# A change to a kernel

A Trainium2 kernel in raw Bass. Each change is traced through the code before it is run; then its result is given, and at the end why.

## The inputs

From the reference program:

~~~python
D_MODEL = 1024
BATCH = 1
SEQ = 512
DEPTH = 1
HEAD_DIM = 64
N_HEADS_NSA = 8
N_KV_NSA = 2
GROUP_NSA = N_HEADS_NSA // N_KV_NSA
N_HEADS_DIL = 8
ROPE_THETA = 500000.0
ROPE_DIM = HEAD_DIM // 4
CMP_BLOCK = 32
CMP_STRIDE = 16
CMP_HIDDEN = 256
SLC_BLOCK = 64
SLC_TOPK = 16
WIN_NSA = 512
DIL_CONFIGS = ((128, 1), (512, 4), (2048, 16))
BAND_BLOCK = 128
SLC_CHUNK = 64
N_EXPERTS = 32
TOP_K = 4
D_FF = D_MODEL
SWIGLU_LIMIT = 7.0
SWIGLU_ALPHA = 1.702
RMS_EPS = 1e-6
NEG_INF = -1e30
FORCE_SCORE = 1e9
Q_NSA = N_HEADS_NSA * HEAD_DIM
KV_NSA = N_KV_NSA * HEAD_DIM
Q_DIL = N_HEADS_DIL * HEAD_DIM
MIX_WIDTH = Q_NSA + Q_DIL
IN_WIDTHS = (Q_NSA, KV_NSA, KV_NSA, KV_NSA, KV_NSA, KV_NSA, KV_NSA, 3 * N_HEADS_NSA, Q_DIL, Q_DIL, Q_DIL)
IN_WIDTH = sum(IN_WIDTHS)
IN_SPLITS = tuple(int(s) for s in np.cumsum(IN_WIDTHS)[:-1])
SCALE = HEAD_DIM ** -0.5
kernel_name = "hybrid_nsa_dilated_moe_layer"
_drawn_inputs = setup_inputs
def setup_inputs(seed: int = 0) -> dict:
    key = jax.random.key(seed)
    ks = jax.random.split(key, 26)
    f32 = jnp.float32
    L = DEPTH
    def nrm(k, shape, scale):
        return jax.random.normal(k, shape, f32) * scale
    def gain(k, shape):
        return 1.0 + 0.05 * jax.random.normal(k, shape, f32)
    start = jax.random.randint(ks[2], (BATCH, 1), 0, 2048, jnp.int32)
    return {
        "x": nrm(ks[0], (BATCH, SEQ, D_MODEL), 1.0),
        "c": nrm(ks[1], (BATCH, D_MODEL), 1.0),
        "positions": start + jnp.arange(SEQ, dtype=jnp.int32)[None, :],
        "w_ada": nrm(ks[3], (L, D_MODEL, 6 * D_MODEL), D_MODEL ** -0.5),
        "b_ada": nrm(ks[4], (L, 6 * D_MODEL), 0.02),
        "g_pre_mix": gain(ks[5], (L, D_MODEL)),
        "g_post_mix": gain(ks[6], (L, D_MODEL)),
        "g_pre_ffn": gain(ks[7], (L, D_MODEL)),
        "g_post_ffn": gain(ks[8], (L, D_MODEL)),
        "w_in": nrm(ks[9], (L, D_MODEL, IN_WIDTH), D_MODEL ** -0.5),
        "cmp_pos": nrm(ks[10], (L, CMP_BLOCK, HEAD_DIM), 0.1),
        "w_cmp_k1": nrm(ks[11], (L, CMP_BLOCK * HEAD_DIM, CMP_HIDDEN), (CMP_BLOCK * HEAD_DIM) ** -0.5),
        "w_cmp_k2": nrm(ks[12], (L, CMP_HIDDEN, HEAD_DIM), CMP_HIDDEN ** -0.5),
        "w_cmp_v1": nrm(ks[13], (L, CMP_BLOCK * HEAD_DIM, CMP_HIDDEN), (CMP_BLOCK * HEAD_DIM) ** -0.5),
        "w_cmp_v2": nrm(ks[14], (L, CMP_HIDDEN, HEAD_DIM), CMP_HIDDEN ** -0.5),
        "g_out_nsa": gain(ks[15], (L, Q_NSA)),
        "g_out_dil": gain(ks[16], (L, Q_DIL)),
        "w_o": nrm(ks[17], (L, MIX_WIDTH, D_MODEL), MIX_WIDTH ** -0.5),
        "w_router": nrm(ks[18], (L, D_MODEL, N_EXPERTS), D_MODEL ** -0.5),
        "b_router": nrm(ks[19], (L, N_EXPERTS), 0.01),
        "w_up": nrm(ks[20], (L, N_EXPERTS, D_MODEL, 2 * D_FF), D_MODEL ** -0.5),
        "b_up": nrm(ks[21], (L, N_EXPERTS, 2 * D_FF), 0.02),
        "w_down": nrm(ks[22], (L, N_EXPERTS, D_FF, D_MODEL), D_FF ** -0.5),
        "b_down": nrm(ks[23], (L, N_EXPERTS, D_MODEL), 0.02),
    }
def setup_inputs(seed=0):
    import zlib
    import numpy as np
    out = dict(_drawn_inputs(seed))
    spreads = {}
    factors = {'b_up': 6.024, 'b_down': 8.0}
    for name, (base, spread) in spreads.items():
        noise = np.random.default_rng([zlib.crc32(name.encode()), seed]).standard_normal(out[name].shape)
        drawn = base * np.exp(spread * noise) if base else spread * noise
        out[name] = __import__('jax').numpy.asarray(drawn.astype(out[name].dtype))
    for name, factor in factors.items():
        out[name] = (out[name] * factor).astype(out[name].dtype)
    return out
~~~

## The kernel

This version passes the check below. Parts that the changes do not touch are left out, as marked.

~~~python
from contextlib import ExitStack
import numpy as np
import concourse.bass as bass
from concourse import mybir
ALU = mybir.AluOpType
ACT = mybir.ActivationFunctionType
AX = mybir.AxisListType
F32 = mybir.dt.float32
BF16 = mybir.dt.bfloat16
I32 = mybir.dt.int32
U32 = mybir.dt.uint32
P = 128
SEQ = 512
D = 1024
NT = SEQ // P
KT = D // P
HD = 64
N_EXP = 32
TOP_K = 4
DFF = 1024
EPS = 1e-6
NEG = -1e30
SLOTS = 32
TILE = 4096
LIMIT = 7.0
ALPHA = 1.702
N_SLC, N_WIN, N_DIL = 0, 1, 2
MAGIC = 12582912.0
MAX_CH = 104
N_CYC = 10
N_PART = 4 * N_CYC + 2
C_ID, C_QUART, C_SEL4, C_KEEP = 0, 128, 129, 130
C_TRI, C_MB, C_MULT, C_CM, C_CV, C_US, C_INVF = 130, 258, 770, 1282, 1410, 1538, 1666
C_PCOL, C_TOK, C_KEYC, C_THIRD, C_ORD, C_SPLIT, C_KEYR, C_I96, C_LESS, C_ALL = 1675, 1676, 1677, 1678, 1679, 1680, 1681, 1713, 1818, 1820
def part_of_ranks():
    rank_at = [27, 24, 10, 5, 30, 14, 4, 21, 16, 1, 20, 13, 8, 26, 9, 2, 23, 11, 7, 19, 17, 0, 22, 15, 6, 28, 12, 3, 29, 18, 25]
    lead = rank_at[0]
    rank_at = [1, 0] + [r + 2 if r < lead else r + 1 for r in rank_at[1:]]
    start, split = np.zeros(N_EXP), np.zeros(N_EXP)
    for x, rank in enumerate(rank_at):
        cycle, n = divmod(x - 1, 3)
        start[rank] = 4 * cycle + (1, 2, 4)[n] if x else 0
        split[rank] = x > 0 and n == 0 and cycle < N_CYC
    return start, split
def shape_constants():
    t = np.zeros((P, C_ALL), np.float32)
    p = np.arange(P)
    q = np.arange(P)
    t[:, C_ID:C_ID + P] = np.eye(P)
    t[:, C_TRI:C_TRI + P] = np.where(q[None] <= p[:, None], 0.0, NEG)
    for blk in range(NT):
        dist = (NT - 1 - blk) * P + p[:, None] - q[None]
        mult = (dist >= 0) * ((dist <= 128).astype(int) + (dist % 4 == 0) + (dist % 16 == 0))
        t[:, C_MULT + blk * P:C_MULT + (blk + 1) * P] = mult
        t[:, C_MB + blk * P:C_MB + (blk + 1) * P] = np.where(mult > 0, 0.0, NEG)
    for i in range(NT):
        c = np.arange(32)
        ok = (c[None] * 16 + 31 <= (i * P + p)[:, None]) & (c[None] < 31)
        t[:, C_CV + 32 * i:C_CV + 32 * (i + 1)] = ok
        t[:, C_CM + 32 * i:C_CM + 32 * (i + 1)] = np.where(ok, 0.0, NEG)
    t[:, C_US:C_US + P] = p[:, None] < q[None]
    t[:, C_THIRD] = p // 3
    t[:, C_INVF:C_INVF + 8] = (np.float32(500000.0) ** (-np.arange(8, dtype=np.float32) / np.float32(8)))[None]
    t[::32, C_SEL4] = 1.0
    t[:, C_PCOL] = p
    t[:, C_TOK] = 4 * (P - p)
    first = np.where(np.arange(N_EXP) < 1, 65536.0, np.where(np.arange(N_EXP) < 2, 32768.0, 0.0))
    t[:, C_KEYR:C_KEYR + N_EXP] = (first - np.arange(N_EXP))[None]
    t[0:N_EXP, C_KEYC] = first - np.arange(N_EXP)
    t[:, C_I96:C_I96 + MAX_CH + 1] = np.arange(MAX_CH + 1)[None]
    t[0:N_EXP, C_ORD], t[0:N_EXP, C_SPLIT] = part_of_ranks()
    t[:, C_LESS], t[:, C_LESS + 1] = -0.5, 0.25
    t[0, C_LESS], t[0, C_LESS + 1] = -0.75, 0.6
    quarter = p // SLOTS
    t[:, C_QUART] = 4 * SEQ + quarter
    return t
def hybrid_layer(nc, a, out):
    x_d, c_d, pos_d = a["x"][0], a["c"], a["positions"]
    w_ada = a["w_ada"][0].rearrange("(p j) n -> p j n", j=KT)
    w_in = a["w_in"][0].rearrange("(kt p) n -> p kt n", p=P)
# ... lines 81 to 86 stand in the diff
    x2_d = nc.dram_tensor("x2_rows", (SEQ, D), F32).ap()
    acc_d = nc.dram_tensor("token_sums", (SEQ, D), F32).ap()
    bias_d = nc.dram_tensor("bias_parts", (N_EXP, 36, D // 4), BF16).ap()
    halves = acc_d.rearrange("s (h n) -> (s h) n", h=2)
    gbf_d = nc.dram_tensor("gain_row", (P, D), F32).ap()
    mod_d = nc.dram_tensor("mod_rows", (2, D), F32).ap()
    with ExitStack() as ctx:
        W_ALL = 53200
        arena = ctx.enter_context(nc.sbuf_tensor("arena", [P, W_ALL], F32))
        ps = ctx.enter_context(nc.psum_tensor("ps", [P, 8, 512], F32))
        def sem(name):
            return ctx.enter_context(nc.semaphore(name))
        def take(at, *shape, parts=P, dt=F32):
            n = int(np.prod(shape))
            v = arena[0:parts, at:at + (n if dt in (F32, I32, U32) else n // 2)]
            if dt != F32:
                v = v.bitcast(dt)
            if len(shape) > 1:
                names = "abcd"[:len(shape)]
                v = v.rearrange(f"p ({' '.join(names)}) -> p {' '.join(names)}",
                                **{k: s for k, s in zip(names[1:], shape[1:])})
            return v
        def bc(ap, axis, n):
            v = ap.unsqueeze(axis)
            shape = list(v.shape)
            shape[axis] = n
            return v.broadcast_to(shape)
        tiles = [[take((6 * (1 - par) + n) * TILE, *((2, 2 * D) if n < 4 else (4, D))) for n in range(6)]
                 for par in range(2)]
        PRE_AT, KEEP_AT = 10 * TILE, 12 * TILE
        stage = [take(0, NT, 512), take(2048, NT, 512)]
        xn = take(0, NT, D)
        cvec, ctmp = take(0, KT), take(KT, 3, KT)
        kdup = take(4096, NT, 6, 2, HD)
        ring = [take(8192, 4096), take(12288, 4096), take(20480, 4096)]
        qraw, qrot, qdil, kdil = [take(16384 + 2048 * n, 4, SEQ) for n in range(4)]
        kslc, kwin = take(24576, 2, SEQ), take(25600, 2, SEQ)
        kc = take(26624, 4, SEQ)
        blk = take(30720, 16, 4, 32)
        hT = take(32768, KT, SEQ)
        xs = take(36864, NT, D)
        gel_u, gel_t, gel_e = take(26624, 256), take(26880, 256), take(27136, 256)
        hidT, hidv = take(27392, 2, P), take(27648, 2, 2, 4, 32)
        p_cmp = take(16384, NT, 256)
        osq = take(4096, KT, SEQ)
        probs = take(26624, 4, 2, SEQ)
        oT = hT
        pcT = take(17408, 2, NT, P)
        w2k, w2v = take(7168, 2, 2, HD), take(7424, 2, HD)
        wv_half = [take(28672, 8, 256), take(4096, 8, 256)]
        bias_f = take(4096, 3 * D // 4)
        bias_b = take(26624, 3, 3 * D // 4, dt=BF16)
        gbf = take(6144, D)
        cur = [KEEP_AT]
        def put(*shape, parts=P, dt=F32):
            n = int(np.prod(shape))
            v = take(cur[0], *shape, parts=parts, dt=dt)
            cur[0] += n if dt in (F32, I32, U32) else (n + 1) // 2
            return v
        ck = put(C_KEEP)
        ident = ck[:, C_ID:C_ID + P]
        bsel = put(3, 4, SLOTS, dt=BF16)
        ab2 = put(16)
        ctab = put(3 * N_PART + 1, parts=1, dt=I32)
        fin = put(20)
        c_act = fin[:, 0:KT]
        biasw = put(4, D // 4, dt=BF16)
        gidx_all, gk = put(MAX_CH, dt=I32), put(NT, TOP_K)
        idxg, idxs, idxf = put(1, dt=I32), put(1, parts=SLOTS, dt=I32), put(1, dt=I32)
        MOE_AT = cur[0]
        xg_in, turned = put(256), put(KT, SLOTS)
        xgT = put(KT, SLOTS)
        sw_g, sw_s, act = put(2, P), put(2, P), put(2, P)
        actT = put(2, 4, SLOTS)
        repl = act.rearrange("p y n -> p (y n)").bitcast(BF16).rearrange("p (i n) -> p i n", n=P)
        in_chunk = take(cur[0], 16, MAX_CH, dt=BF16)
        row_all = take(cur[0] + 8 * MAX_CH, MAX_CH, parts=SLOTS, dt=I32)
        ybuf = put(D)[SLOTS:2 * SLOTS, :]
        gate_all = put(MAX_CH)
        in_slot = sw_g.rearrange("p y n -> p (y n)").bitcast(BF16).rearrange("p (n s) -> p n s", s=SLOTS)
# ... lines 167 to 189 left out
        ROUTE_AT = PRE_AT + TILE
# ... lines 191 to 236 left out
        FIN_AT = 0 * TILE
        acc_in, gained_y = take(FIN_AT, NT, D), take(FIN_AT + TILE, NT, D)
        result, squared = take(FIN_AT + 2 * TILE, NT, D), take(FIN_AT + 3 * TILE, D)
        x2fin, gbf_fin = take(FIN_AT + 4 * TILE, NT, D), take(FIN_AT + 5 * TILE, D)
# ... lines 241 to 245 left out
        at_ring = {item: n for n, (item, slot) in enumerate(RING)}
        IN_COLS = [(0, 512), (512, 1024), (1024, 1304), (1304, 1816), (1816, 2328), (2328, 2840)]
        def ring_view(n):
            (kind, m), slot = RING[n]
            v = ring[slot]
# ... lines 251 to 296 left out
        diag_ready, diag_ps, wo_ps, x2_ready, x2_out, xn2_out, logit_ps, mask_ready, count_ps, ctab_ready = [
            sem(n) for n in ("diag_ready", "diag_ps", "wo_ps", "x2_ready", "x2_out", "xn2_out", "logit_ps",
                             "mask_ready", "count_ps", "ctab_ready")]
        gx_in, gx_out = sem("gx_in"), sem("gx_out")
        tile_in = [[sem(f"tile_in{par}{n}") for n in range(6)] for par in range(2)]
        tile_used = [sem(f"tile_used{n}") for n in range(6)]
# ... lines 303 to 343 left out
        def _(sp):
# ... lines 345 to 357 left out
                sp.dma_start(posi[:, :], pos_d.rearrange("a (i p) -> p (a i)", p=P),
                             allow_slow_non_contiguous=True).then_inc(pos_in, 16)
            def load_rows():
                by_place = a["b_ada"][:, 3 * D:5 * D].rearrange("l (z p j) -> p (l z) j", z=2, p=P)
                sp.dma_start(vp[:, 0:2, :], by_place, allow_slow_non_contiguous=True).then_inc(wr_in, 16)
                sp.dma_start(vp[:, 2, :], a["g_pre_ffn"].rearrange("l (p j) -> p (l j)", p=P),
                             allow_slow_non_contiguous=True).then_inc(wr_in, 16)
                sp.dma_start(brow[:, :], a["b_router"].broadcast_to([P, 32])).then_inc(wr_in, 16)
            def slot_used(n):
                kind, m = RING[n][0]
                done, count = {"ada": (ada_ps if m < PE_ADA else row_sb, ADA_AT.get(m, 0) + 1), "in": (pj_ps, NT * (m + 1)), "c1": (hid_u, 1),
                               "wo": (wo_ps, 2 * (2 * NT - 1 + m))}[kind]
                sp.wait_ge(done, count)
            for n, ((kind, m), slot) in enumerate(RING):
                if before_in_slot(n):
                    slot_used(before_in_slot(n)[-1])
                if kind == "ada":
                    src = w_ada[:, :, m * 512:(m + 1) * 512]
                elif kind == "in":
                    src = w_in[:, :, IN_COLS[m][0]:IN_COLS[m][1]]
                elif kind == "c1":
                    src = w_c1[0]
                else:
                    src = w_o[:, :, m * 512:(m + 1) * 512]
                sp.dma_start(ring_view(n), src).then_inc(ring_in[slot], 16)
                if (kind, m) == ("ada", 3):
                    load_table()
                if (kind, m) == ("in", 1):
                    load_rows()
                    for dup in range(2):
                        sp.dma_start(w2k[:, :, dup, :], a["w_cmp_k2"][0].rearrange("(j p) d -> p j d", p=P))\
                          .then_inc(wr_in, 16)
                    sp.dma_start(w2v[:, :, :], a["w_cmp_v2"][0].rearrange("(j p) d -> p j d", p=P)).then_inc(wr_in, 16)
                    sp.dma_start(wr[:, :, :], a["w_router"][0].rearrange("(p k) e -> p k e", p=P)).then_inc(wr_in, 16)
                if (kind, m) == ("in", 5):
                    sp.wait_ge(gb_sb, 2)
                    sp.dma_start(gbf_d, gbf).then_inc(gbf_out, 16)
                if (kind, m) == ("ada", 9):
                    sp.wait_ge(bias_out, 96)
                    sp.dma_start(wv_half[0], w_c1[1][:, 0:8, :]).then_inc(wv_in, 16)
                if (kind, m) == ("ada", 10):
                    sp.wait_ge(tg_ps, at_group[("dup", 5)] + 1)
                    sp.dma_start(wv_half[1], w_c1[1][:, 8:16, :]).then_inc(wv_in, 16)
            def load_tile(n, par, e):
                part = w_up[n] if n < 4 else w_dn[n - 4]
                src = part[:, bass.ds(e, 1)] if not isinstance(e, int) else part[:, e:e + 1]
                sp.dma_start(take((6 * (1 - par) + n) * TILE, TILE), src.rearrange("p e n -> p (e n)"))\
                  .then_inc(tile_in[par][n], 16)
            def load_bias(b4, e):
                src = bias_d[bass.ds(e, 1)] if not isinstance(e, int) else bias_d[e:e + 1]
                sp.dma_start(biasw[0:36, b4, :], src.rearrange("e r n -> (e r) n")).then_inc(biasw_in[b4], 16)
            sp.wait_ge(bconst, BCONST)
            fill = halves.rearrange("(r p) n -> p r n", p=P)
            for half in range(2):
                sp.dma_start(fill[:, 4 * half:4 * half + 4], bc(zero, 1, 4)).then_inc(filled, 16)
            sp.wait_ge(osum_ps, 1)
            load_tile(0, 1, 1)
            load_tile(1, 1, 1)
            load_tile(4, 1, 1)
            load_tile(5, 1, 1)
            for i in range(NT):
                sp.wait_ge(x2_ready, i + 1)
                sp.dma_start(x2_d[i * P:(i + 1) * P, :], xs[:, i, :]).then_inc(x2_out, 16)
                sp.wait_ge(xn_ready, NT + i + 1)
                if i:
                    sp.wait_ge(xn2_out, 16 * i)
                sp.dma_start(xn2_d[4 * i * P:4 * (i + 1) * P, :].rearrange("(p h) n -> p (h n)", h=4), yrow[i % 2])\
                  .then_inc(xn2_out, 16)
                if i == 0:
                    load_tile(0, 0, 0)
                    load_tile(1, 0, 0)
                if i == NT - 2:
                    slot_used(at_ring[("wo", 0)])
                    load_tile(2, 1, 1)
                    slot_used(at_ring[("wo", 1)])
                    load_tile(3, 1, 1)
            def of_place(table, q, lo, hi):
                return sp.value_load(ctab[0:1, bass.ds(q + table, 1)] if not isinstance(q, int)
                                     else ctab[0:1, q + table:q + table + 1], min_val=lo, max_val=hi)
            sp.wait_ge(bias_out, 96)
# ... lines 438 to 448 stand in the diff
            sp.wait_ge(ctab_ready, 1)
            sp.wait_ge(idx_ready, 2)
            sp.wait_ge(gate_ready, 3)
            load_tile(5, 0, 0)
            def load_expert(q, done, par, slot):
                e = of_place(ORD, q, 0, N_EXP - 1)
# ... lines 455 to 461 stand in the diff
                    load_tile(n, par, e)
            with sp.Fori(0, N_CYC) as cyc:
                load_expert(cyc * 4 + 2, cyc * 4 + 1, 1, 1)
                load_expert(cyc * 4 + 4, cyc * 4 + 3, 1, 3)
                load_expert(cyc * 4 + 5, cyc * 4 + 4, 0, 0)
            sp.wait_ge(gbf_out, 16)
            total = of_place(FIRST, N_PART, N_PART, MAX_CH - 3)
            sp.wait_ge(tile_used[5], of_place(FIRST, N_PART - 1, N_PART - 1, MAX_CH - 4))
            sp.dma_start(gbf_fin, gbf_d).then_inc(x2_back, 16)
            sp.dma_start(x2fin, x2_d.rearrange("(i p) n -> p i n", p=P)).then_inc(x2_back, 16)
            sp.wait_ge(written, total * 16 + FILLED)
            for i in range(NT):
                sp.dma_start(acc_in[:, i, :], acc_d[P * i:P * (i + 1)])\
                  .then_inc(fin_in[i], 16)
            for i in range(NT):
                sp.wait_ge(fin_dve, i + 1)
                sp.dma_start(out[i * P:(i + 1) * P, :], result[:, i, :]).then_inc(out_done, 16)
            sp.wait_ge(out_done, 16 * NT)
        @block.gpsimd
        def _(pool):
            pool.wait_ge(ring_in[0], 32)
            pool.dma_start(bias_f[:, 0:512], a["b_up"][0].rearrange("e (h n) -> (e h) n", h=4)).then_inc(bias_in, 16)
            pool.dma_start(bias_f[:, 512:768], a["b_down"][0].rearrange("e (h n) -> (e h) n", h=4)).then_inc(bias_in, 16)
            pool.memset(onesb, 1.0).then_inc(bconst, 1)
            pool.memset(ones_f, 1.0).then_inc(bconst, 1)
            pool.memset(biasw, 0.0).then_inc(bconst, 1)
            pool.memset(zero, 0.0).then_inc(bconst, 1)
            pool.wait_ge(bias_in, 32)
            pool.wait_ge(ev_dve, 4)
            for part in range(3):
                split = bias_b[:, part, :]
                pool.tensor_copy(split, bias_f).then_inc(bias_split, 1)
                pool.wait_ge(bias_split, 2 * part + 1)
                if part < 2:
                    pool.tensor_tensor(bias_f, bias_f, split, ALU.subtract).then_inc(bias_split, 1)
                    pool.wait_ge(bias_split, 2 * part + 2)
            for part in range(3):
                up_rows = bass.AP(bias_d.tensor, bias_d.offset + part * 256,
                                  [[36 * 256, N_EXP], [6 * 256, 4], [3 * 256, 2], [1, 256]])
                down_rows = bass.AP(bias_d.tensor, bias_d.offset + (24 + part) * 256,
                                    [[36 * 256, N_EXP], [3 * 256, 4], [1, 256]])
                pool.dma_start(up_rows, bias_b[:, part, 0:512]).then_inc(bias_out, 16)
                pool.dma_start(down_rows, bias_b[:, part, 512:768]).then_inc(bias_out, 16)
            pool.wait_ge(pos_in, 32)
            pool.wait_ge(consts_in, 16)
            pool.tensor_copy(identb, ident).then_inc(bconst, 1)
            for dst, at, n in ((trib, C_TRI, P), (usb, C_US, P), (mb_b, C_MB, 512), (cm_b, C_CM, P),
                               (expb[:, 0:1], C_PCOL, 1)):
                pool.tensor_copy(dst, const(at, n)).then_inc(bconst, 1)
            pool.tensor_copy(ordb[:, 0:32], const(C_ORD, 1).broadcast_to([P, 32])).then_inc(bconst, 1)
            pool.tensor_copy(ordb[:, 32:33], const(C_SPLIT, 1)).then_inc(bconst, 1)
            pool.tensor_scalar(tokb[:, :, 0], const(C_TOK, 1).broadcast_to([P, NT]), -1.0, None, ALU.mult)\
                .then_inc(bconst, 1)
            for i in range(NT):
                pool.memset(tokb[:, i, 1:2], -4.0 * P * (NT - 1 - i)).then_inc(bconst, 1)
            pool.tensor_scalar(bsel.rearrange("p y g s -> p (y g) s"), bc(const(C_I96, 12), 2, SLOTS),
                               const(C_THIRD, 1), None, ALU.is_equal).then_inc(bconst, 1)
            pool.wait_ge(bias_out, 96)
            pool.memset(blk[:, :, :, 31:32], 0.0).then_inc(blk_zero, 1)
            def add_squares(pr):
                if pr % 4:
                    dst = osq[:, pr // 4 * 4, :]
                    pool.wait_ge(o_sq, pr + 1)
                    pool.tensor_tensor(dst, dst, osq[:, pr, :], ALU.add).then_inc(sq_added, 1)
                    pool.wait_ge(sq_added, pr - pr // 4)
            for u, (ty, pr, rows) in enumerate(units):
                pool.wait_ge(scl_ready, u + 1)
                for n, (i, at) in enumerate(rows):
                    pb = probs[:, u % 4, 1, span(i, at)]
                    ins = pool.tensor_scalar(pb, pb, scl[:, u % 4, 2 * n + 1:2 * n + 2], None, ALU.mult)
                ins.then_inc(scaled_pool, 1)
                if u - 4 in pair_last:
                    add_squares(pair_last[u - 4])
            add_squares(6)
            add_squares(7)
            pool.wait_ge(pv_done, UNITS)
            for i in range(NT):
                pool.tensor_scalar(repl[0:32, i].rearrange("p (g s) -> p g s", g=4), bc(ident[0:32, 0:32], 1, 4),
                                   4.0 * P * (NT - i) if i else 1.0, None, ALU.mult).then_inc(repl_ready, 1)
            pool.memset(xg_in, 0.0).then_inc(rows_zero, 1)
            pool.tensor_copy(idxs, const(C_PCOL, 1)[0:SLOTS]).then_inc(row_idx_moved, 1)
            pool.wait_ge(rows_zero, 1)
            pool.wait_ge(row_idx_moved, 1)
            def scatter(sums, rows):
                pool.indirect_dma_start(sums, bass.IndirectOffsetOnAxis(idxs, 0), rows, None,
# ... lines 547 to 550 left out
            def gather(rows):
                pool.indirect_dma_start(xg_in, None, xn2_d, bass.IndirectOffsetOnAxis(rows, 0),
# ... lines 553 to 563 left out
            def add_rows(c):
                pool.wait_ge(written, c * 16 + FILLED)
                pool.sem_inc(turn, 1)
                pool.tensor_copy(idxs, row_all[:, bass.ds(c, 1)]).then_inc(row_idx_moved, 1)
# ... lines 568 to 573 left out
            with pool.Fori(0, total) as c:
                pool.wait_ge(gathered, c * 16 + 48)
                pool.sem_inc(turn, 1)
                pool.tensor_copy(idxg, gidx_all[:, bass.ds(c + 3, 1)]).then_inc(idx_moved, 1)
# ... lines 578 to 583 left out
        def _(act_e):
# ... lines 585 to 740 left out
            with act_e.Fori(0, total) as c:
# ... lines 742 to 744 left out
                act_e.wait_ge(tile_used[5], c + 1)
                act_e.wait_ge(written, c * 16 + FILLED)
                act_e.sem_inc(act_turn, 1)
                for g in range(4):
                    rows = slice(SLOTS * g, SLOTS * (g + 1))
                    ins = act_e.activation(ybuf[:, 256 * g:256 * (g + 1)], ps[rows, 5, 0:256], ACT.Copy,
                                           scale=gate_all[rows, bass.ds(c, 1)])
# ... lines 752 to 766 left out
        def _(v):
# ... lines 768 to 928 left out
            for q in range(4):
                src = bass.AP(kc.tensor, kc.offset + q * SEQ, [[kc.ap[0][0], P], [2, 16], [16, 31]])
# ... lines 931 to 1062 left out
            v.wait_ge(logit_ps, 1)
# ... lines 1064 to 1071 left out
            def route(i):
                v.wait_ge(logit_ps, i + 2)
# ... lines 1074 to 1212 left out
            with v.Fori(0, total) as c:
# ... lines 1214 to 1238 left out
                v.wait_ge(tile_used[3], c + 1)
# ... lines 1240 to 1280 left out
        def _(pe):
# ... lines 1282 to 1312 left out
            def turn_tiles(part):
                for kt in part:
# ... lines 1315 to 1558 left out
            ins.then_inc(logit_ps, 1)
# ... lines 1560 to 1570 left out
            def logits(i):
# ... lines 1572 to 1576 left out
                ins.then_inc(logit_ps, 1)
# ... lines 1578 to 1581 left out
            pe.wait_ge(o_ev, 8)
            wo = [arrived(("wo", n)) for n in range(2)]
            for i in range(NT):
                for n in range(2):
                    t = 2 * i + n
                    for grp in range(2):
                        if t >= 2:
                            pe.wait_ge((y_nsa, y_sum)[grp], t - 1)
                        for j in range(4):
                            kt = grp * 4 + j
                            ins = pe.matmul(ps[:, t % 2 * 2 + grp, :], oT[:, kt, i * P:(i + 1) * P], wo[n][:, kt, :],
                                            start=(j == 0), stop=(j == 3))
                        ins.then_inc(wo_ps, 1)
                        if t == 0 and grp == 0:
                            square_sums()
                    if i:
                        (turn_x2, logits)[n](i - 1)
            pe.wait_ge(y_nsa, 2 * NT - 1)
            keep_warm(5)
            turn_x2(NT - 1)
            keep_warm(2)
            logits(NT - 1)
            keep_warm(4)
            pe.wait_ge(mask_ready, NT)
            for i in range(NT):
                for j in range(i + 1):
                    pe.matmul(ps[:, 5, 32 * i:32 * (i + 1)], usb if j == i else onesb, maskb[:, j, :],
                              start=(j == 0), stop=(j == i))
            for i in range(NT):
                pe.matmul(ps[:, 6, 0:32], onesb, maskb[:, i, :], start=(i == 0), stop=(i == NT - 1))
            for i in range(NT):
                ins = pe.matmul(ps[0:32, 6, 32:33], maskb[:, i, :], onesb[:, 0:1], start=(i == 0), stop=(i == NT - 1))
            ins.then_inc(count_ps, 1)
            pe.wait_ge(order_sb, FIRST_IN)
            for i in range(NT):
                for g in range(4):
                    ins = pe.matmul(ps[SLOTS * g:SLOTS * (g + 1), 1, 0:2], first_slot[:, i, :], tokb[:, i, :],
                                    start=(i == 0), stop=(i == NT - 1))
            ins.then_inc(order_ps, 1)
            pe.wait_ge(order_sb, ABOVE)
            pe.matmul(ps[0:32, 7, 0:32], onesb[0:32, 0:32], above, start=True, stop=True).then_inc(order_ps, 1)
            pe.wait_ge(order_sb, AT_RANK)
            pe.matmul(ps[0:32, 7, 64:66], at_rank, ordb[0:32, 31:33], start=True, stop=True)
            pe.matmul(ps[0:32, 7, 32:64], ordb[0:32, 0:32], at_rank, start=True, stop=True).then_inc(order_ps, 1)
            pe.wait_ge(order_sb, LATER)
            pe.matmul(ps[:, 7, 96:128], n_b[0], later, start=True, stop=False)
            pe.matmul(ps[:, 7, 96:128], n_b[1], later2, start=False, stop=True)
            pe.matmul(ps[:, 7, 128:160], n_b[0], next1, start=True, stop=True)
            pe.matmul(ps[:, 7, 160:192], n_b[0], identb[0:32, 0:32], start=True, stop=True).then_inc(order_ps, 1)
            pe.wait_ge(order_sb, TABLES)
            pe.matmul(ps[0:1, 4, ORD:ORD + N_PART], expb[0:32, 0:1], at_pos[0], start=True, stop=True)
            for n in range(2):
                pe.matmul(ps[0:1, 4, NCH:NCH + N_PART], n_b[n][:, 0:1], at_pos[n], start=(n == 0), stop=(n == 1))
            for n in range(2):
                ins = pe.matmul(ps[0:1, 4, FIRST:FIRST + N_PART + 1], n_b[n][:, 0:1], before_pos[n][:, 0:N_PART + 1],
                                start=(n == 0), stop=(n == 1))
            ins.then_inc(order_ps, 1)
            keep_warm(8)
            pe.wait_ge(pick_ready, 1)
            for i in range(1, NT):
                for k in range(TOP_K):
                    n = TOP_K * (i - 1) + k
                    pe.matmul(ps[0:32, 3, MAX_CH * i:MAX_CH * (i + 1)], in_slot[:, n, :], in_chunk[:, n, :],
                              start=(k == 0), stop=(k == TOP_K - 1))
            pe.wait_ge(pick_ready, 2)
            for n in range(16):
                ins = pe.matmul(ps[0:32, 3, 0:MAX_CH], in_slot[:, n, :], tok_chunk[:, n, :], start=(n == 0), stop=(n == 15))
            ins.then_inc(pick_ps, 1)
            keep_warm(1)
            pe.wait_ge(picked_sb, 1)
            pe.wait_ge(repl_ready, NT)
            for i in range(NT):
                ins = pe.matmul(ps[:, 2, 0:MAX_CH], repl[0:32, i, :], picked[:, i, :], start=(i == 0),
                                stop=(i == NT - 1))
            ins.then_inc(spread_ps, 1)
            for m in range(3):
                pe.wait_ge(gate_ready, m + 1)
                for n in range(16):
                    ins = pe.matmul(ps[0:32, 6, 0:MAX_CH], in_slot_gate[m][:, n, :], in_chunk[:, n, :],
                                    start=(m == 0 and n == 0), stop=(m == 2 and n == 15))
# ... lines 1662 to 1668 stand in the diff
                chunks = of_part(NCH, 1, 16)
                first = of_part(FIRST, 0, MAX_CH)
                with pe.Fori(0, chunks) as j:
                    c = first + j
                    def out_of(bank, g):
                        return ps[SLOTS * g:SLOTS * (g + 1), bank, 0:256]
# ... lines 1675 to 1681 stand in the diff
                                ins = pe.matmul(out_of(y, g), xgT[:, 2 * n + k, :],
                                                tiles[par][n][:, k, at:at + 256],
                                                start=(n == 0 and k == 0), stop=False)
                        if y:
                            ins.then_inc(tile_used[n], 1)
                        if n == 3:
                            pe.wait_ge(biasw_in[slot], bias_loads)
                            for g in range(4):
                                ins = pe.matmul(out_of(y, g), bsel[:, y, g, :], biasw[:, slot, :],
                                                start=False, stop=True)
                            ins.then_inc(up_ps[y], 1)
                    pe.wait_ge(y_ready, c + 1)
                    for g in range(4):
                        pe.matmul(out_of(5, g), bsel[:, 2, g, :], biasw[:, slot, :], start=True, stop=False)
                    for y in range(2):
                        pe.wait_ge(actT_ready[y], c + 1)
                        pe.wait_ge(tile_in[par][4 + y], loads)
                        for k in range(4):
                            for g in range(4):
                                ins = pe.matmul(out_of(5, g), actT[:, y, k, :],
# ... lines 1702 to 1715 stand in the diff
def kernel(**inputs):
    import concourse.bacc as _bacc
    from concourse.bass_utils import run_bass_kernel_spmd as _run
    nc = _bacc.Bacc("TRN2", target_bir_lowering=False, num_devices=1)
    arrays, args = {}, {}
    for name in _INS:
        arr = np.ascontiguousarray(inputs[name])
        arrays[f"in_{name}"] = arr
        args[name] = nc.dram_tensor(f"in_{name}", arr.shape, mybir.dt.from_np(arr.dtype), kind="ExternalInput").ap()
    out = nc.dram_tensor("out_y", (SEQ, D), F32, kind="ExternalOutput").ap()
    hybrid_layer(nc, args, out)
    r = _run(nc, [arrays], core_ids=[0])
    return np.asarray(r.results[0]["out_y"]).reshape(1, SEQ, D)
~~~

## The check

Each version is built for the chip and then run in the instruction-level simulator with its race detector on. The run must end, and the outputs must be finite and agree with the reference within bounds. A version can fail by a data race, a semaphore race, a deadlock, NaN or inf, wrong values, a read of memory that it has not written, or a refusal by the build. The simulator fills memory that was never written with NaN and refuses most reads of bytes that still belong to an earlier tile.

## Change 1, to the kernel above

~~~diff
--- before.py
+++ after.py
@@ -81,6 +81,7 @@
     w_o = a["w_o"][0].rearrange("(kt p) n -> p kt n", p=P)
     w_c1 = [a[n][0].rearrange("(m p) n -> p m n", p=P) for n in ("w_cmp_k1", "w_cmp_v1")]
     w_up = a["w_up"][0].rearrange("e (p z j) n -> z p e (j n)", p=P, z=4)
+    w_up2 = a["w_up"][0].rearrange("e (p z j) n -> z p e (j n)", p=P, z=2)
     w_dn = a["w_down"][0].rearrange("e (y p g) n -> y p e (g n)", p=P, y=2)
     consts = nc.inline_tensor(shape_constants(), name="shape_table").ap()
     xn2_d = nc.dram_tensor("xn2_rows", (4 * SEQ, D // 4), F32).ap()
@@ -438,11 +439,11 @@
             sp.wait_ge(bconst, BCONST)
             load_bias(2, 1)
             load_bias(0, 0)
+            sp.wait_ge(logit_ps, NT + 1)
+            load_tile(2, 0, 0)
             sp.wait_ge(tile_tr, TILE_2 + 2 * NT)
             sp.wait_ge(x2_out, 16 * NT)
             load_tile(3, 0, 0)
-            sp.wait_ge(logit_ps, NT + 1)
-            load_tile(2, 0, 0)
             sp.wait_ge(xn2_out, 16 * NT)
             sp.wait_ge(mask_ready, NT)
             load_tile(4, 0, 0)
@@ -455,7 +456,14 @@
                 used = of_place(FIRST, done, 1, MAX_CH)
                 if par:
                     load_bias(slot, e)
-                for n in range(6):
+                for n in (0, 1):
+                    sp.wait_ge(tile_used[n], used)
+                    load_tile(n, par, e)
+                sp.wait_ge(tile_used[2], used)
+                sp.wait_ge(tile_used[3], used)
+                sp.dma_start(take((6 * (1 - par) + 2) * TILE, 2 * TILE), w_up2[1][:, bass.ds(e, 1)].rearrange("p e n -> p (e n)"))\
+                  .then_inc(tile_in[par][3], 16)
+                for n in (4, 5):
                     sp.wait_ge(tile_used[n], used)
                     if not par and n == 4:
                         load_bias(slot, e)
@@ -1662,7 +1670,7 @@
             ins.then_inc(gate_ps, 1)
             pe.wait_ge(idx_ready, 1)
             pe.wait_ge(ctab_ready, 1)
-            def part(q, par, slot, loads, bias_loads):
+            def part(q, par, slot, loads, bias_loads, with_third):
                 def of_part(table, lo, hi):
                     at = ctab[0:1, q + table:q + table + 1] if isinstance(q, int) else ctab[0:1, bass.ds(q + table, 1)]
                     return pe.value_load(at, min_val=lo, max_val=hi)
@@ -1675,7 +1683,7 @@
                     pe.wait_ge(xgT_ready, c + 1)
                     for y, n in UP_ORDER:
                         if y == 0:
-                            pe.wait_ge(tile_in[par][n], loads)
+                            pe.wait_ge(tile_in[par][3 if n == 2 and with_third else n], loads)
                         for k in range(2):
                             for g in range(4):
                                 at = y * D + 256 * g
@@ -1702,14 +1710,14 @@
                                                 tiles[par][4 + y][:, k, 256 * g:256 * (g + 1)],
                                                 start=False, stop=(y == 1 and k == 3))
                         ins.then_inc(tile_used[4 + y], 1)
-            part(0, 1, 2, 16, 16)
-            part(1, 0, 0, 16, 16)
+            part(0, 1, 2, 16, 16, False)
+            part(1, 0, 0, 16, 16, False)
             pe_only = bass.OrderedEngineSet([pe.engine])
             with nc.Fori(0, N_CYC, engines=pe_only, hint_back_edge=True) as cyc:
-                part(cyc * 4 + 2, 1, 1, cyc * 32 + 32, cyc * 16 + 16)
-                part(cyc * 4 + 3, 0, 0, cyc * 16 + 16, cyc * 16 + 16)
-                part(cyc * 4 + 4, 1, 3, cyc * 32 + 48, cyc * 16 + 16)
-                part(cyc * 4 + 5, 0, 0, cyc * 16 + 32, cyc * 16 + 32)
+                part(cyc * 4 + 2, 1, 1, cyc * 32 + 32, cyc * 16 + 16, True)
+                part(cyc * 4 + 3, 0, 0, cyc * 16 + 16, cyc * 16 + 16, True)
+                part(cyc * 4 + 4, 1, 3, cyc * 32 + 48, cyc * 16 + 16, True)
+                part(cyc * 4 + 5, 0, 0, cyc * 16 + 32, cyc * 16 + 32, True)
 _INS = ["x", "c", "positions", "w_ada", "b_ada", "g_pre_mix", "g_post_mix", "g_pre_ffn", "g_post_ffn", "w_in",
         "cmp_pos", "w_cmp_k1", "w_cmp_k2", "w_cmp_v1", "w_cmp_v2", "g_out_nsa", "g_out_dil", "w_o", "w_router",
         "b_router", "w_up", "b_up", "w_down", "b_down"]
~~~

### Trace

1. Hunks in order.
 - `w_up2`: a second view of `w_up` with z=2.
 - SP prologue: `wait_ge(logit_ps, NT + 1)` and `load_tile(2, 0, 0)` move ahead of the `tile_tr` and `x2_out` waits and `load_tile(3, 0, 0)`.
 - `load_expert`: tiles 0 and 1 as before; tiles 2 and 3 become one DMA after waits on `tile_used[2]` and `tile_used[3]`, incrementing `tile_in[par][3]`; tiles 4 and 5 keep their loop.
 - PE `part`: new parameter `with_third`.
 - PE wait: for n == 2, `tile_in[par][3]` replaces `tile_in[par][2]` when the flag is set.
 - Calls: False for parts 0 and 1, True for the four parts in the loop.

2. Do the fused source bytes match? `w_up` has z=4, so 1024 = 128·4·2 and row = 8p + 2z + j. Tile 2 holds rows 8p+4 and 8p+5; tile 3 holds 8p+6 and 8p+7. `w_up2` has z=2, j=4 and row = 8p + 4z + j, so `w_up2[1]` gives rows 8p+4 to 8p+7, each with 2048 columns. That is 8192 elements per partition in the order tile 2 then tile 3. `(j n)` has steps 2048 and 1, so it merges into one contiguous run. The contents match.

3. Does the destination match? `take((6 * (1 - par) + 2) * TILE, 2 * TILE)` covers, for par 1, columns 8192 to 16384, the slots of n=2 and n=3. For par 0 it covers 32768 to 40960, again n=2 and n=3. `tiles[par][n]` starts at `(6 * (1 - par) + n) * TILE` with shape (2, 2048), so tile 3 begins exactly 4096 after tile 2. Both sides are [128, 8192]: `[:, bass.ds(e, 1)]` gives (p, 1, 8192) and the rearrange flattens it. Each partition is a 32 KiB run, and 128 such runs over 16 engines are far below the 65,535 descriptors the Trainium skill's DMA page allows per engine on SP. The outer dim of 128 uses all 16 engines.

4. Semaphore values for par 1. The prologue `load_tile(2, 1, 1)` and `load_tile(3, 1, 1)` bring `tile_in[1][2]` and `tile_in[1][3]` to 16. Part 0 runs with loads=16 and the flag False, so it waits on each tile's own semaphore. Cycle 0: the load for part 2 brings `tile_in[1][3]` to 32, and part 2 waits for 0·32+32 = 32. The load for part 4 brings it to 48, and part 4 waits for 48. Cycle 5: part 22 waits for 192; before it there were 1 + 10 loads, and its own is the 12th, 12·16 = 192. Cycle 9: part 40 waits for 336 = 16·21, and 1 + 20 loads were issued. All agree.

5. Semaphore values for par 0. The prologue brings `tile_in[0][2]` and `tile_in[0][3]` to 16. Part 1 waits for 16 on each. Part 3 in cycle 0 uses the same expert and waits for 16 on `tile_in[0][3]` at n=2. Does that prove tile 2 has landed? Part 1 on the same PE queue already waited for `tile_in[0][2]` >= 16, and `chunks` is loaded with minimum 1, so that wait was executed. Part 5 waits for 32, supplied by the first fused load. In cycle 9 part 41 waits for 176 = 16·11, with 1 + 10 loads. `tile_in[par][2]` stays at 16, and no printed wait asks for more.

6. Can two fused loads be in flight on one `tile_in[par][3]`, letting the wait pass early? The next one is issued only after `tile_used[3]` reaches `used`, which PE raises on matmuls after its own wait on the previous count. For q=2, `used` is FIRST[1], the chunks of part 0; for q=4 it is FIRST[3], covering part 2; for q=5 it is FIRST[4], covering part 3. So each load waits until the last part using the old contents has finished with them. At most one DMA per semaphore is outstanding.

7. Overwrite of data still being read: the fused DMA writes both slots, so it needs both readers done. `sp.wait_ge(tile_used[2], used)` and `sp.wait_ge(tile_used[3], used)` both stand before it. The increments sit on the last y=1 matmul of each tile, and the Trainium skill's TensorE page says matmuls complete in program order, so y=0 reads issued earlier are done too. The write over the first `load_tile(2, 0, 0)` is also ordered, through part 1's wait on `tile_in[0][2]`.

8. Does delaying the tile 2 load until tile 3 is released make a cycle? SP holds for part q−2 of the same parity to complete its tile 3 matmuls. That part needs only loads SP has already issued. Tiles 4 and 5 of q follow in SP's queue, and are needed only by part q. `load_bias(slot, e)` for par 0 still comes after `tile_used[4]`, since n == 4 remains in the second loop. No wait points back.

9. Prologue move: what lies under tile 2 of par 0? Its columns are 32768 to 36864, which is `hT`, also named `oT`. Its printed PE readers are the `wo` matmuls, all issued before `logits(NT - 1)`. The first `logit_ps` increment precedes them and each `logits(i)` adds one, so NT+1 = 5 means the last logits group is done. PE order carries the `wo` reads and whatever turned data the logits consume. The writers of that data are ordered before PE's reads. Bodies of `turn_x2` and `logits` are left out.

10. Did the `tile_tr` or `x2_out` wait protect tile 2? `x2_out` concerns stores out of `xs` at 36864 to 40960, which is tile 3, and `load_tile(3, 0, 0)` still stands after both waits. The increments of `tile_tr` are left out; its target TILE_2 + 2·NT fits the turns of x2, which the PE calls before the matching logits, so the new first wait would imply them. An access to 32768–36864 covered only by `tile_tr` cannot be excluded from printed lines, but none is shown. `yrow` stores are guarded by `xn2_out`, which stood after `load_tile(2, 0, 0)` before as well and still stands before tile 4.

11. Could the earlier `logit_ps` wait deadlock? All x2 and xn2 stores are already issued by the i loop, and `load_tile(3, 0, 0)` feeds only part 1. The logits need `wo`, `w_router` and the x2 turn, none behind this wait. It closes.

12. The tail: `acc_in`, `result`, `squared`, `x2fin` and `gbf_fin` reuse par 1's region. The early two wait for `tile_used[5]` at FIRST[41], after part 40; the rest follow `written` at total. PE has waited for the final fused par 1 load through `tile_in[1][3]` >= 336, so nothing is in flight there.

13. Weighing: addresses, bytes and counts of the fused load agree on the first, middle and last trips, and both releases are waited for. The riskiest new access is the fused write into the tile 2 slot, closed by `sp.wait_ge(tile_used[2], used)` together with the PE wait on `tile_in[par][3]`. The remaining doubt is the earlier `load_tile(2, 0, 0)` over `hT`, which `sp.wait_ge(logit_ps, NT + 1)` covers as far as printed lines show. The version is expected to pass.

Verdict before the run: it passes the check (chance of passing: 91 in 100).

### Result

The version passed the check. It also gave the right result on a Trainium2 chip.

## Why change 1 passed

A near version failed with a data race:

~~~text
RaceCondition: Single-core race (core 0)
WRITE(arena) without proper synchronization with prior op READ(arena) which is PE instruction #2168, but this WRITE is only synchronized with PE instructions through #2160. The current op is SDMA packets on HWDGE queue of SP (qSPDynamicHW) engines 0,1,2,3,4,5,6,7,8,9,10,11 (#86 on engine 0).
Prior Instruction I-5013 :  PE Matmult out=[dt.float32@ps_set+395776:[[4096, 32], [1, 256]]] in=[dt.bfloat16@arena_set+99274:[[106400, 128], [1, 256]], dt.bfloat16@arena_set+98916:[[106400, 128], [1, 32]]] start_tensor_calc=True stop_tensor_calc=False tile_size=(128, 32) tile_position=(0, 96) 
[cut]
~~~

From that version to this one:

~~~diff
--- before.py
+++ after.py
@@ -464,8 +464,8 @@
                 sp.dma_start(take((6 * (1 - par) + 2) * TILE, 2 * TILE), w_up2[1][:, bass.ds(e, 1)].rearrange("p e n -> p (e n)"))\
                   .then_inc(tile_in[par][3], 16)
-                if not par:
-                    load_bias(slot, e)
                 for n in (4, 5):
                     sp.wait_ge(tile_used[n], used)
+                    if not par and n == 4:
+                        load_bias(slot, e)
                     load_tile(n, par, e)
             with sp.Fori(0, N_CYC) as cyc:
~~~

The place where it could most easily have broken is the slot 0 bias load when `load_expert` runs with par 0. Parts 3 and 5 of a cycle both read `biasw[:, 0, :]`, so the load for `cyc * 4 + 5` must wait until part `cyc * 4 + 3` has finished its bias matmuls. `tile_used[3]` is too early for that: it is raised on the y=1 matmul of tile 3, before the y=1 `bsel[:, y, g, :]` matmuls and before those with `bsel[:, 2, g, :]` into bank 5. `tile_used[4]` is raised after all of them. This version calls `load_bias(slot, e)` only after `sp.wait_ge(tile_used[n], used)` with n == 4.

The near version called it straight after the fused DMA, behind the waits on `tile_used[0]` to `tile_used[3]` only. Its message fits: 12 DMA engines is the largest divisor of 36 rows up to 16 (the Trainium skill's DMA page), and `load_bias` moves 36 rows. The reader has start True, stop False and tile position (0, 96), so it is likely the g=3 bank 5 bias matmul. Four y=1 bias matmuls plus four bank 5 ones give the distance from #2160 to #2168, which likely puts the `tile_used[3]` increment at #2160.

The deciding rule, from the code and the message, is that a buffer that one engine reads may be rewritten by another engine's DMA only behind a semaphore raised after its last read.

The trace in hindsight. The forecast was right. The address and count steps (2 to 7) hold when recounted, including 192 for part 22, 336 for part 40 and 176 for part 41. Step 8 quotes the decisive placement, "still comes after `tile_used[4]`", but only while looking for a deadlock; it never says that `tile_used[3]` precedes the bias reads, and step 13 ranks another access as the riskiest.

Step 8 is false in "needed only by part q": with par 0, the tiles loaded for part 5 also serve part 7, which waits for the same count, 32. Step 11 is false in the same way in "feeds only part 1": the tile of `load_tile(3, 0, 0)` also serves part 3, which waits for the same count, 16, as step 5 says.

Steps 9 and 10 rested on left-out bodies and `tile_tr` increments. The clean run settles the early `load_tile(2, 0, 0)` for the simulator's race detector.

To carry over. When per-tile waits and loads are fused or reordered, check any other load that sat among them, here the bias load. Find the last read of its buffer and confirm that the semaphore it now waits on is raised after that read.
